# A change to a kernel

A Trainium2 kernel in raw Bass. Each change is traced through the code before it is run; then its result is given, and at the end why.

## The inputs

From the reference program:

~~~python
D_MODEL = 1024
BATCH = 1
SEQ = 512
DEPTH = 2
DEC_BATCH = 8
DEC_SEQ = 8
PAST_LEN = 2048
PAGE_SIZE = 128
N_A_LAYERS = DEPTH // 2
N_B_LAYERS = DEPTH - N_A_LAYERS
D_FF = 2816
EXPAND = 2
D_INNER = EXPAND * D_MODEL
SSM_HEAD_DIM = 64
SSM_HEADS = D_INNER // SSM_HEAD_DIM
SSM_GROUPS = 4
SSM_D_STATE = 128
CONV_WIDTH = 4
CONV_DIM = D_INNER + 2 * SSM_GROUPS * SSM_D_STATE
D_IN_PROJ = D_INNER + CONV_DIM + SSM_HEADS
SSD_CHUNK = 128
WINDOW = 128
ATT_HEAD_DIM = 64
N_Q_HEADS = D_MODEL // ATT_HEAD_DIM
N_KV_HEADS = 4
Q_PER_KV = N_Q_HEADS // N_KV_HEADS
NORM_EPS = 1e-5
kernel_name = 'hybrid_ssd_swa_yoco_step'
_drawn_inputs = setup_inputs
def setup_inputs(seed: int = 0) -> dict:
    key = jax.random.key(seed)
    ks = iter(jax.random.split(key, 32))
    f32 = jnp.float32
    def nrm(shape, scale):
        return jax.random.normal(next(ks), shape, f32) * scale
    def gain(shape):
        return 1.0 + 0.05 * jax.random.normal(next(ks), shape, f32)
    dt0 = jnp.exp(jax.random.uniform(next(ks), (N_A_LAYERS, SSM_HEADS), f32,
                                     math.log(1e-3), math.log(1e-1)))
    return {
        'x_prompt': nrm((BATCH, SEQ, D_MODEL), 1.0),
        'x_sample': nrm((DEC_BATCH, DEC_SEQ, D_MODEL), 1.0),
        'state_ssm': nrm((N_A_LAYERS, DEC_BATCH, SSM_HEADS, SSM_HEAD_DIM, SSM_D_STATE), 0.1),
        'state_conv': nrm((N_A_LAYERS, DEC_BATCH, CONV_WIDTH - 1, CONV_DIM), 1.0),
        'cache_k_win': nrm((DEC_BATCH, WINDOW, N_KV_HEADS, ATT_HEAD_DIM), 1.0),
        'cache_v_win': nrm((DEC_BATCH, WINDOW, N_KV_HEADS, ATT_HEAD_DIM), 1.0),
        'ffn1_norm': gain((DEPTH, D_MODEL)),
        'ffn1_w_gu': nrm((DEPTH, D_MODEL, 2 * D_FF), D_MODEL ** -0.5),
        'ffn1_w_down': nrm((DEPTH, D_FF, D_MODEL), D_FF ** -0.5),
        'mix_norm': gain((DEPTH, D_MODEL)),
        'ffn2_norm': gain((DEPTH, D_MODEL)),
        'ffn2_w_gu': nrm((DEPTH, D_MODEL, 2 * D_FF), D_MODEL ** -0.5),
        'ffn2_w_down': nrm((DEPTH, D_FF, D_MODEL), D_FF ** -0.5),
        'ssm_w_in': nrm((N_A_LAYERS, D_MODEL, D_IN_PROJ), D_MODEL ** -0.5),
        'ssm_conv_w': jax.random.uniform(next(ks), (N_A_LAYERS, CONV_WIDTH, CONV_DIM), f32, -0.5, 0.5),
        'ssm_conv_b': nrm((N_A_LAYERS, CONV_DIM), 0.02),
        'ssm_dt_bias': dt0 + jnp.log(-jnp.expm1(-dt0)),
        'ssm_a_log': jnp.log(jax.random.uniform(next(ks), (N_A_LAYERS, SSM_HEADS), f32, 1.0, 16.0)),
        'ssm_d': gain((N_A_LAYERS, SSM_HEADS)),
        'ssm_gate_norm': gain((N_A_LAYERS, D_INNER)),
        'ssm_w_out': nrm((N_A_LAYERS, D_INNER, D_MODEL), D_INNER ** -0.5),
        'kv_norm': gain((D_MODEL,)),
        'w_kv': nrm((D_MODEL, 2 * N_KV_HEADS * ATT_HEAD_DIM), D_MODEL ** -0.5),
        'attn_w_q': nrm((N_B_LAYERS, D_MODEL, N_Q_HEADS * ATT_HEAD_DIM), D_MODEL ** -0.5),
        'attn_sinks': nrm((N_B_LAYERS, N_Q_HEADS), 0.5),
        'attn_w_o': nrm((N_B_LAYERS, N_Q_HEADS * ATT_HEAD_DIM, D_MODEL), (N_Q_HEADS * ATT_HEAD_DIM) ** -0.5),
        'final_norm': gain((D_MODEL,)),
    }
def setup_inputs(seed=0):
    import zlib
    import numpy as np
    out = dict(_drawn_inputs(seed))
    spreads = {}
    factors = {'ffn2_norm': 2.807, 'attn_sinks': 3.584}
    for name, (base, spread) in spreads.items():
        noise = np.random.default_rng([zlib.crc32(name.encode()), seed]).standard_normal(out[name].shape)
        drawn = base * np.exp(spread * noise) if base else spread * noise
        out[name] = __import__('jax').numpy.asarray(drawn.astype(out[name].dtype))
    for name, factor in factors.items():
        out[name] = (out[name] * factor).astype(out[name].dtype)
    return out
~~~

## The kernel

This version passes the check below. Parts that the changes do not touch are left out, as marked.

~~~python
from contextlib import ExitStack
import numpy as np
import concourse.bass as bass
from concourse import mybir
F32 = mybir.dt.float32
F32R = mybir.dt.float32r
ALU = mybir.AluOpType
ACT = mybir.ActivationFunctionType
P = 128
D_MODEL, D_FF = 1024, 2816
SEQ, DEC_BATCH, DEC_SEQ = 512, 8, 8
S = DEC_BATCH * DEC_SEQ
T = SEQ + S
HALF = T // 2
NK = D_MODEL // P
NF = D_FF // P
# ... lines 17 to 20 left out
L = 128
# ... lines 22 to 49 left out
PLAN = unit_plan()
# ... lines 51 to 60 left out
FFN = ("gu0", "gu1", "gu2", "gu3")
PLAIN = 3
SEVEN = NF - PLAIN
# ... lines 64 to 80 left out
Y_ORDER = EARLY + tuple(t for t in range(NX) if t not in EARLY)
# ... lines 82 to 92 left out
def build(nc, w, x_in, params, consts, att_consts, dt_params, conv_state, ssm_state, ssm_state_t, cache_kt, cache_v,
          cache_kv, y_out, ssm_p_out, ssm_s_out, conv_p_out, conv_s_out, kwin_p_out, vwin_p_out, kv_kept_out,
          kv_new_out, cum_rows):
    with ExitStack() as ctx:
# ... lines 97 to 120 left out
        part = ffn("part", [P, 3, HALF])
        silu = ffn("silu", [P, T])
        up = part[:, 0:2, :]
# ... lines 124 to 200 left out
        psum = ctx.enter_context(nc.psum_tensor("psum", [P, 8, 512], F32))
        acc = psum[:, 0:4, :]
        nrm = psum[:, 4:6, :]
        bank = [psum[:, b, :] for b in range(8)]
        def sem(name):
            return ctx.enter_context(nc.semaphore(name))
# ... lines 207 to 209 left out
        product = sem("product")
        p1_kept = sem("p1_kept")
        part_ready = sem("part_ready")
# ... lines 213 to 232 left out
        h_lo = sem("h_lo")
# ... lines 234 to 243 left out
        conv_saved = sem("conv_saved")
        cleared = sem("cleared")
        dt_act = sem("dt_act")
        dt_dve = sem("dt_dve")
        dt_turned = sem("dt_turned")
        dt_kept = sem("dt_kept")
        b_turned, cb_done = sem("b_turned"), sem("cb_done")
        b_kept = sem("b_kept")
        cb_kept = sem("cb_kept")
        bm_ready = sem("bm_ready")
        z_tanh, z_ready = sem("z_tanh"), sem("z_ready")
        x_turned = sem("x_turned")
        cum_done, cum_kept, rows_stored = sem("cum_done"), sem("cum_kept"), sem("rows_stored")
        a_loaded = sem("a_loaded")
        gap_ready, e_ready, e2_ready = sem("gap_ready"), sem("e_ready"), sem("e2_ready")
        xdt_ready, xdd_ready = sem("xdt_ready"), sem("xdd_ready")
        m_ready = sem("m_ready")
        s_ready, ss_ready = sem("s_ready"), sem("ss_ready")
        h_step = sem("h_step")
        h0_loaded, h0t_loaded = sem("h0_loaded"), sem("h0t_loaded")
        h0_decayed = sem("h0_decayed")
        ss_final = sem("ss_final")
        decay_ready = sem("decay_ready")
        ssd_done = sem("ssd_done")
        skip_ready = sem("skip_ready")
        ys_raw, ys_kept = sem("ys_raw"), sem("ys_kept")
        y_step = sem("y_step")
        ysq, gsum_step = sem("ysq"), sem("gsum_step")
        hp_stored, hs_stored = sem("hp_stored"), sem("hs_stored")
        cnew_stored = sem("cnew_stored")
        gnorm_sum = sem("gnorm_sum")
        gvar, grstd = sem("gvar"), sem("grstd")
        yn_ready, y_hi, y_lo = sem("yn_ready"), sem("y_hi"), sem("y_lo")
        y_stored = sem("y_stored")
        def out_of(pair):
            return acc[:, 2 * pair:2 * pair + 2, 0:HALF]
        def halves(ap):
            return ap.rearrange("p (a n) -> p a n", a=2)
        def tiles_of(t):
            return lambda k: t[:, k, :]
        def hid(i):
            return hidA[:, i, :] if i < PLAIN else hidA[:, i - NF + NA, :] if i >= NF - PLAIN else hidB[:, i - PLAIN, :]
# ... lines 286 to 292 stand in the diff
            s, at = (PLAN[ph] + (p - 3) // 2) % 2, (p - 3) % 2 * NK // 2 * P
            own = slice(at, at + NK // 2 * P)
            return whi[s][:, own], wlo[s][:, own], op_raw[1 + s][:, own]
        def quarters(ph, g):
            gate, up = (wraw[RAW[PLAN[ph] + 2 * g + u]] for u in range(2))
            cut = NK // 2 * P
            return gate[:, 0:cut], gate[:, cut:2 * cut], up[:, 0:cut], up[:, cut:2 * cut]
        def raw_wait(engine, n, step=0):
            engine.wait_ge(raw_loaded[RAW[n]], 16 * LOADS[n] + step)
        kv_turned = sem("kv_turned")
        kv_kept = sem("kv_kept")
        scores_done = sem("scores_done")
        soft = sem("soft")
        p_exp = sem("p_exp")
        den = sem("den")
        p_ready = sem("p_ready")
        p_turned, pt_ready = sem("p_turned"), sem("pt_ready")
        pv_done = sem("pv_done")
        o_hi, o_lo = sem("o_hi"), sem("o_lo")
        qsam_ready = sem("qsam_ready")
        ksam_ready = sem("ksam_ready")
        ssc_done = sem("ssc_done")
        ssoft = sem("ssoft")
        sp_exp, sden, sp_ready = sem("sp_exp"), sem("sden"), sem("sp_ready")
        sn_ready, sp_turned, spt_ready, spn_ready, spv_done = sem("sn_ready"), sem("sp_turned"), sem("spt_ready"), sem("spn_ready"), sem("spv_done")
        kcache_loaded, vsam_loaded = sem("kcache_loaded"), sem("vsam_loaded")
        att_loaded, att_cleared = sem("att_loaded"), sem("att_cleared")
        win_stored, new_stored, cache_moved = sem("win_stored"), sem("new_stored"), sem("cache_moved")
        block = ctx.enter_context(nc.Block())
        def column(at, c, stride=1):
            return prm[:, at + c * stride:at + c * stride + 1] if isinstance(c, int) else prm[:, bass.ds(c * stride + at, 1)]
        def att_col(at, head):
            return attc[:, at + head:at + head + 1] if isinstance(head, int) else attc[:, bass.ds(head + at, 1)]
        def sample_out(kp):
            return bank[1 + 2 * kp][:, 0:256].rearrange("p (b g t) -> p g b t", b=DEC_BATCH, g=QH // KVH)
        def sample_of(t, kp):
            return t[:, kp:NK:2, SEQ:T].rearrange("p g (b t) -> p g b t", b=DEC_BATCH)
        @block.sync
        def _(sp):
            sp.dma_start(wraw[0][:], w[0]).then_inc(raw_loaded[0], 16)
            for k in range(NK):
                sp.dma_start(x[:, k, :], x_in[:, k, :]).then_inc(x_loaded[k], 16)
                if k == 1:
                    sp.dma_start(wraw[1][:], w[1]).then_inc(raw_loaded[1], 16)
            def stream(a, b):
                pairs = (b - a) // 2
                with sp.Fori(0, pairs) as i:
# ... lines 340 to 347 left out
            def gate_up(ph):
                n, before = PLAN[ph], FFN.index(ph) * SEVEN
# ... lines 350 to 360 left out
                with sp.Fori(0, (NF - PLAIN - 2) // 2) as i:
                    for b in range(2):
                        sp.wait_ge(op_lo, 14 * i + 7 * (before + b + 1))
# ... lines 364 to 366 left out
                sp.wait_ge(op_lo, 7 * (before + SEVEN - 2))
                for u in range(2):
                    load(n + 2 * NF - 2 + u)
                sp.wait_ge(op_lo, 7 * (before + SEVEN - 1))
# ... lines 371 to 375 left out
            for half in range(2):
                cols = slice(half * HALF, (half + 1) * HALF)
                for i, (a, b) in enumerate(Y_PARTS):
                    sp.wait_ge(y_ready, len(Y_PARTS) * half + i + 1)
                    sp.dma_start(y_out[:, a:b, cols], ybuf[:, a:b, cols]).then_inc(y_stored, 16)
# ... lines 381 to 387 left out
        def _(pe):
            def unit(n, step, width, pair, hi, lo, k0, start, stop, k_wait=None, norm_after=None, used=None, middle=None):
# ... lines 390 to 392 left out
                for k in range(width):
                    if k_wait is not None:
                        pe.wait_ge(k_wait[0], k_wait[1] + k + 1)
                    products = ((whi, hi), (whi, lo), (wlo, hi))
                    for i, (wt, m) in enumerate(products):
                        for half in range(2):
                            last = pe.matmul(acc[:, 2 * pair + half, 0:HALF], wt[s][:, k * P:(k + 1) * P],
# ... lines 400 to 402 left out
                    if used is not None and k < width - 1:
                        last.then_inc(used, 1)
                    if norm_after is not None and k == (5 if norm_after else 1):
                        norm(norm_after)
                    if middle is not None and k == 1:
# ... lines 408 to 413 left out
            def first_unit():
                for i, (wt, m, w_ready, x_ready) in enumerate(((whi, xhi, weights_hi, xg_hi), (whi, xlo, weights_hi, xg_lo),
                                                               (wlo, xhi, weights_lo, xg_hi))):
                    pe.wait_ge(w_ready, 1)
                    for k in range(NK):
                        pe.wait_ge(x_ready, k + 1)
                        for half in range(2):
                            last = pe.matmul(acc[:, half, 0:HALF], wt[0][:, k * P:(k + 1) * P],
# ... lines 422 to 424 left out
            def half_unit(n, step, pair, part, rhs=(xhi, xlo)):
                s = n % 2
                if part == 0:
                    pe.wait_ge(weights_lo, n + step + 1)
                for k in range(4 * part, 4 * part + 4):
                    for i, (wt, m) in enumerate(((whi, rhs[0]), (whi, rhs[1]), (wlo, rhs[0]))):
                        for half in range(2):
                            last = pe.matmul(acc[:, 2 * pair + half, 0:HALF], wt[s][:, k * P:(k + 1) * P],
                                             m[:, k, half * HALF:(half + 1) * HALF],
                                             start=k == 0 and i == 0, stop=k == NK - 1 and i == 2)
                if part == 1:
                    last.then_inc(units_done, 1)
            def norm(e):
                pe.wait_ge(sumsq, NK * (e + 1))
                if e == 0:
                    pe.wait_ge(c_loaded, 16)
                for half in range(2):
                    last = pe.matmul(nrm[:, half, 0:HALF], cst[:, C_ONES:C_ONES + P], sqsum[:, half * HALF:(half + 1) * HALF],
                                     start=True, stop=True)
                last.then_inc(norm_sum, 1)
            def last_norm(half):
                cols = slice(half * HALF, (half + 1) * HALF)
                pe.wait_ge(sumsq, NK * NORM["final"] + NK - 1)
                pe.matmul(nrm[:, half, 0:HALF], cst[:, C_ONES:C_ONES + P], sqsum[:, cols], start=True, stop=False)
                pe.wait_ge(last_square, half + 1)
                pe.matmul(nrm[:, half, 0:HALF], cst[:, C_ONES:C_ONES + P], sq[:, cols], start=False,
                          stop=True).then_inc(norm_sum, 1)
            def last_tile(n, pair, widths):
                unit(n, 0, widths[0], pair, tiles_of(hhi), hlo, 0, True, False)
                for half in range(2):
                    for a in (1, 2):
                        s = (n + a) % 2
                        if half == 0:
                            pe.wait_ge(weights_lo, n + a + 1)
                        for k in range(widths[a]):
                            for i, (wt, m) in enumerate(((whi, tiles_of(hhi)), (whi, hlo), (wlo, tiles_of(hhi)))):
                                last = pe.matmul(acc[:, 2 * pair + half, 0:HALF], wt[s][:, k * P:(k + 1) * P],
                                                 m(UNIT * a + k)[:, half * HALF:(half + 1) * HALF],
                                                 start=False, stop=a == 2 and k == widths[2] - 1 and i == 2)
                            if half == 1 and a == 1 and k == 4:
                                last_norm(0)
                    last.then_inc(half_done, 1)
                last_norm(1)
# ... lines 468 to 482 stand in the diff
                            pe.wait_ge(b_lo, 7 * f + p + 1)
                        pe.wait_ge(op_lo, 7 * i + (7 * before + count))
                    ready(0, 1)
                    if not first or before:
                        pe.wait_ge(p1_kept, i + before)
                    times(0)
                    ready(1, 2)
                    if not first or before:
# ... lines 491 to 498 stand in the diff
                        pe.wait_ge(h_ready, NF * f + PLAIN)
                    times(3)
# ... lines 501 to 510 stand in the diff
                        if n + 2 * g + u == 0:
                            first_unit()
                            continue
                        unit(n + 2 * g + u, 0, NK, (m + u) % 2, tiles_of(xhi), tiles_of(xlo), 0, True, True,
# ... lines 515 to 522 stand in the diff
                def body(i, first=False):
                    for d in range(2):
                        pe.wait_ge(evicted, m + 2 * i + d + 1)
                        for a, width in enumerate(widths):
                            by_tile = first and d == 0
                            if not (kwise or by_tile):
                                pe.wait_ge(ready, before + UNIT * a + width)
                            unit(n + per * d + a, 2 * per * i, width, (m + d) % 2, hi, lo, UNIT * a, a == 0,
                                 a == per - 1, (ready, before + UNIT * a) if by_tile else None)
                if not kwise and not done:
                    body(0, True)
                with pe.Fori(1, NK // 2 - 1 if last else NK // 2) as i:
                    body(i)
                if last:
                    at = 2 * per * (NK // 2 - 1)
                    pe.wait_ge(evicted, m + NK - 1)
                    for a, width in enumerate(widths):
                        unit(n + at + a, 0, width, m % 2, hi, lo, UNIT * a, a == 0, a == per - 1)
                    pe.wait_ge(evicted, m + NK)
                    last_tile(n + at + per, (m + 1) % 2, widths)
            def key_value():
                n, m = PLAN["kv"], TILE["kv"]
                for c in range(4):
                    pe.wait_ge(evicted, m + c + 1)
                    unit(n + c, 0, NK, (m + c) % 2, tiles_of(xhi), tiles_of(xlo), 0, True, True,
                         (xg_lo, NK * XG["kv"]) if c == 0 else None, norm_after=NORM["kv"] if c == 0 else None,
                         used=xg_used if c == 3 else None)
            def b_and_c():
                pe.wait_ge(evicted, TILE["dt"] + 1)
                unit(PLAN["dt"], 0, NK, 0, tiles_of(xhi), tiles_of(xlo), 0, True, True, (xg_lo, NK * XG["dt"]), norm_after=NORM["dt"])
                for c in range(2 * GROUPS):
                    pe.wait_ge(evicted, TILE["bc"] + c + 1)
                    half_unit(PLAN["bc"] + c, 0, (c + 1) % 2, 0)
                    if c == 6:
                        turn_dt()
                    if c == 7:
                        b_c_product(0)
                    half_unit(PLAN["bc"] + c, 0, (c + 1) % 2, 1)
            def b_c_product(g):
                pe.wait_ge(conv_done, 2 * (GROUPS + g) + 2)
                if g == 1:
                    pe.wait_ge(cum_kept, 5)
                if g:
# ... lines 566 to 570 left out
                for c in range(NC):
                    cols = slice(c * L, (c + 1) * L)
                    pe.matmul(bank[7][:, cols], BT[:, g, cols], CT[:, g, cols], start=True, stop=True)
# ... lines 574 to 619 left out
            def outputs(p, g):
# ... lines 621 to 635 left out
                for c in range(NC):
                    cols = slice(c * L, (c + 1) * L)
                    for h, rows in enumerate(both):
                        pe.matmul(bank[7][rows, cols], xdt[:, c, rows], E[p % 2][:, h, cols], start=True, stop=True)
# ... lines 640 to 643 left out
            def heads():
                n, m = PLAN["xz"], TILE["xz"]
                def body(p, g, first=False, more=True, stats=None):
# ... lines 647 to 664 left out
                    if stats is not None:
# ... lines 666 to 679 left out
            def out_products(d, first, end):
                n = PLAN["out"] + 2 * (first // NK) + d
                pe.wait_ge(weights_lo, n + 1)
                for i in range(first, end):
                    pe.wait_ge(y_lo, i + 1)
                    t, cols = Y_ORDER[i], slice(i % NK * P, (i % NK + 1) * P)
                    for a, (wt, y) in enumerate(((whi, yhi), (whi, ylo), (wlo, yhi))):
                        for half in range(2):
                            last = pe.matmul(acc[:, 2 * d + half, 0:HALF], wt[n % 2][:, cols],
# ... lines 689 to 711 left out
            def turn_keys_values():
                pe.wait_ge(evicted, TILE["q"] + 2)
                for c in range(2):
                    for b in range(NC):
                        pe.transpose(psum[:, 2 + b // 2, (b % 2) * 256 + c * P:(b % 2) * 256 + (c + 1) * P],
# ... lines 717 to 721 left out
            def scores(j, kp):
                pe.wait_ge(evicted, TILE["q"] + j + 3)
                for c in range(NC):
# ... lines 725 to 727 left out
                    for h in range(2):
                        rows = slice(HD * h, HD * (h + 1))
                        last = pe.matmul(psum[:, 2 + 2 * h + lo_col // 512, lo_col % 512:lo_col % 512 + (keys.stop - keys.start)],
# ... lines 731 to 733 left out
            def turn_probs(j, h, b):
# ... lines 735 to 739 left out
                for t in range(2 * NC - 1):
                    last = pe.transpose(psum[:, b + t // 4, (t % 4) * P:(t % 4 + 1) * P],
# ... lines 742 to 752 left out
            def attention():
# ... lines 754 to 769 left out
                with pe.Fori(1, QH // KVH) as g:
                    body(g, 0)
                    body(g, 1)
            def sample_scores():
# ... lines 774 to 777 left out
                for b in range(DEC_BATCH):
                    for kv in range(KVH):
                        last = pe.matmul(psum[32 * kv:32 * kv + 32, (1, 3, 7)[b // 3], (b % 3) * KS:(b % 3 + 1) * KS],
# ... lines 781 to 783 left out
            def o_products(d, half, ks, first=False, end=False):
                n = PLAN["o"] + d
                pe.wait_ge(weights_lo, n + 1)
                for k in ks:
                    pe.wait_ge(o_lo, k + 1 if half == 0 else NK + k % 2 + 1)
                    for i, (wt, src) in enumerate(((whi, ohi), (whi, olo), (wlo, ohi))):
                        last = pe.matmul(acc[:, 2 * d + half, 0:HALF], wt[n % 2][:, k * P:(k + 1) * P],
# ... lines 791 to 793 left out
            def turn_samples():
                for part in range(2):
                    pe.wait_ge(sp_ready, part + 1)
                    for b in range(4 * part, 4 * part + 4):
                        last = pe.transpose(bank[4 + part][:, (b % 4) * P:(b % 4 + 1) * P], psam[:, b, 0:WINDOW], ident)
# ... lines 799 to 855 left out
        def _(act):
# ... lines 857 to 864 left out
                act.activation(xhi[:, k, :], x[:, k, :], ACT.Copy, scale=prm[:, gain + k:gain + k + 1] if isinstance(k, int)
                               else prm[:, bass.ds(k + gain, 1)]).then_inc(xg_hi, 1)
            def rms(e):
                act.wait_ge(norm_sum, e + 1)
                if e:
                    act.wait_ge(evicted, LAST_SCALED[e])
                act.activation(halves(rstd[:]), nrm[:, :, 0:HALF], ACT.Ln, scale=1.0 / D_MODEL, bias=eps[:]).then_inc(log_ready, 1)
                act.wait_ge(log_ready, e + 1)
                act.activation(rstd[:], rstd[:], ACT.Exp, scale=-0.5).then_inc(rstd_ready, 1)
            def gate_up(ph, with_norm=True):
                n, m, f = PLAN[ph], TILE[ph], FFN.index(ph)
                before = f * SEVEN
                def b_high(p):
                    act.wait_ge(b_raw, 12 * f + (4, 9, 11, 8, 10, 8, 12)[p])
                    act.activation(Bhi[:, p, :, :], Braw[:, p, :, :], ACT.Copy).then_inc(b_hi, 1)
                def raw_high(p, quarter):
                    act.activation(operand(ph, p)[0], quarter, ACT.Copy).then_inc(op_hi, 1)
                def sum_high(p, i, which):
                    act.wait_ge(op_sum, 4 * i + (4 * before + which))
                    hi, _, raw = operand(ph, p)
                    act.activation(hi, raw, ACT.Copy).then_inc(op_hi, 1)
                def plain_silu(g):
                    act.wait_ge(evicted, m + 2 * g + 3)
                    act.activation(silu[:], silu[:], ACT.Silu).then_inc(silu_ready, 1)
                def hidden_hi(i):
                    act.activation(hhi[:, i, :], hid(i), ACT.Copy).then_inc(h_hi, 1)
                def seven(i, g, step, last=False):
                    a11, a12, a21, a22 = quarters(ph, g + 1) if not last else [None] * 4
                    act.wait_ge(product, 7 * i + (7 * before + 1))
                    act.wait_ge(h_ready, i + (NF * f + PLAIN))
                    act.activation(part[:, 0, :], of_p[0], ACT.Copy).then_inc(p1_kept, 1)
                    if last:
                        hidden_hi(0)
                        hidden_hi(1)
                        act.wait_ge(product, 7 * i + (7 * before + 2))
                        hidden_hi(2)
                        hidden_hi(3)
                        act.wait_ge(product, 7 * i + (7 * before + 3))
                        hidden_hi(4)
                        hidden_hi(5)
                    else:
                        raw_wait(act, n + 2 * g + 2, step)
# ... lines 907 to 912 stand in the diff
                        hidden_hi(6)
                        hidden_hi(7)
                        act.wait_ge(product, 7 * i + (7 * before + 5))
# ... lines 916 to 922 stand in the diff
                    if last:
                        for k in range(9, 12):
                            hidden_hi(k)
                        act.wait_ge(product, 7 * i + (7 * before + 7))
                        first_down(1)
                        for k in range(12, NF):
                            if k == NF - 1:
                                act.wait_ge(h_ready, NF * (f + 1))
                            hidden_hi(k)
                    else:
                        sum_high(5, i + 1, 4)
                        act.wait_ge(product, 7 * i + (7 * before + 7))
                        raw_wait(act, n + 2 * g + 3, step)
                        raw_high(6, a22)
                def first_down(u):
                    k = n + 2 * NF + u
                    raw_wait(act, k)
                    act.activation(whi[k % 2][:], wraw[RAW[k]][:], ACT.Copy).then_inc(weights_hi, 1)
                if with_norm and ph != "gu0":
                    rms(NORM[ph])
                split_hi(n + 2, 0)
                if ph == "gu0":
                    rms(NORM[ph])
                plain_silu(0)
                split_hi(n + 3, 0)
                b_high(B11)
                split_hi(n + 4, 0)
                plain_silu(1)
                b_high(T1)
                b_high(T2)
                split_hi(n + 5, 0)
                b_high(B21)
                b_high(T3)
                b_high(B22)
                if not with_norm:
                    b_high(T4)
                plain_silu(2)
                a11, a12, a21, a22 = quarters(ph, PLAIN)
                raw_wait(act, n + 2 * PLAIN)
                raw_high(0, a11)
                act.wait_ge(units_done, n + 2 * PLAIN - 1)
                raw_high(3, a12)
# ... lines 965 to 972 left out
                raw_high(6, a22)
                act.sem_inc(weights_hi, 2 * SEVEN)
                with act.Fori(0, (SEVEN - 3) // 2) as j:
                    for b in range(2):
                        seven(2 * j + b, PLAIN + b, 16 * j)
                for i in range(SEVEN - 3, SEVEN):
                    seven(i, PLAIN + i, 0, last=i == SEVEN - 1)
            def last_gained(k, cols=slice(0, T)):
                act.activation(ybuf[:, k, cols], x[:, k, cols], ACT.Copy,
                               scale=prm[:, G_FINAL + k:G_FINAL + k + 1] if isinstance(k, int)
                               else prm[:, bass.ds(k + G_FINAL, 1)]).then_inc(y_gained, 1)
            def residual(ph, per, gain, last=False, kwise=False):
                n, m = PLAN[ph], TILE[ph]
                def body(i, splits=2 * per, skip=0):
                    for d in range(2):
# ... lines 988 to 990 left out
                        if gain is not None:
# ... lines 992 to 998 left out
                with act.Fori(1 if kwise else 0, NK // 2 - 1) as i:
# ... lines 1000 to 1025 left out
            def softplus(part):
                s1, e, u, ln, r = dts
                if part == 0:
# ... lines 1029 to 1083 left out
            def heads():
                n = PLAN["xz"]
                def body(p, first=False, more=True, stats=None):
# ... lines 1087 to 1093 left out
                    if more:
# ... lines 1095 to 1098 left out
                        if stats is not None:
# ... lines 1100 to 1139 left out
            def group_log(g, b):
                act.wait_ge(gnorm_sum, g + 1)
                act.activation(gsum[:, g, :], psum[:, b:b + 2, :].rearrange("p b n -> p (b n)")[:, 0:T], ACT.Ln,
# ... lines 1143 to 1170 left out
            def attention():
                n, m = PLAN["q"], TILE["q"]
                def copy_probs(j, heads=2):
                    for h in range(heads):
                        act.wait_ge(p_turned, 2 * j + h + 1)
                        act.wait_ge(pv_done, j)
                        act.activation(PT[:, h, :, :].rearrange("p t q -> p (t q)"),
                                       psum[:, 6:8, :].rearrange("p b n -> p (b n)")[:, 0:(2 * NC - 1) * P],
# ... lines 1179 to 1192 left out
                def body(g, kp, first=False):
                    j = 2 * g + kp
                    if first:
                        act.wait_ge(kv_turned, 1)
                        act.activation(VT[:].rearrange("p b v -> p (b v)").rearrange("p (a n) -> p a n", a=2), psum[:, 2:4, :],
# ... lines 1198 to 1215 left out
                with act.Fori(1, QH // KVH) as g:
# ... lines 1217 to 1227 left out
            def sample_attention():
                for part in range(2):
                    act.wait_ge(sp_turned, part + 1)
                    act.activation(PTs[:, 4 * part:4 * part + 4, :].rearrange("p b r -> p (b r)"), bank[4 + part],
# ... lines 1232 to 1262 left out
            for half in range(2):
                cols = slice(half * HALF, (half + 1) * HALF)
                act.wait_ge(x_last, half + 1)
                act.activation(sq[:, cols], x[:, NK - 1, cols], ACT.Square).then_inc(last_square, 1)
                last_gained(NK - 1, cols)
                act.wait_ge(norm_sum, NORM["final"] + half + 1)
                act.activation(rstd[:, cols], nrm[:, half, 0:HALF], ACT.Ln, scale=1.0 / D_MODEL,
                               bias=eps[:]).then_inc(log_ready, 1)
                act.wait_ge(log_ready, NORM["final"] + half + 1)
                act.activation(rstd[:, cols], rstd[:, cols], ACT.Exp, scale=-0.5).then_inc(rstd_ready, 1)
        @block.vector
        def _(dve):
# ... lines 1275 to 1290 left out
            def gate_up(ph, gain, with_norm=True):
                n, m, f = PLAN[ph], TILE[ph], FFN.index(ph)
                before = f * SEVEN
# ... lines 1294 to 1305 left out
                def low(p, i, count, quarter=None):
                    dve.wait_ge(op_hi, 7 * i + (7 * before + count))
# ... lines 1308 to 1310 left out
                    dve.tensor_tensor(lo, raw if quarter is None else quarter, hi.bitcast(F32),
                                      ALU.subtract).then_inc(op_lo, 1)
                def total_wait(i, count):
                    dve.wait_ge(op_sum, 4 * i + (4 * before + count))
# ... lines 1315 to 1329 left out
                def gather(i, out, p, other, count=None):
                    if count is not None:
                        dve.wait_ge(part_ready, 7 * i + (7 * before + count))
                    dve.tensor_tensor(out, of_p[p], other, ALU.add).then_inc(part_ready, 1)
                def done(i, p):
                    dve.wait_ge(product, 7 * i + (7 * before + p))
                def seven(i, g, step, out, last=False):
                    a11, a12, a21, a22 = quarters(ph, g + 1) if not last else [None] * 4
                    done(i, 2)
                    if last:
                        hidden_lo(0)
                    else:
                        raw_wait(dve, n + 2 * g + 2, step)
                        raw_wait(dve, n + 2 * g + 3, step)
                        op_total(1, a21, a22, ALU.add)
                    done(i, 3)
                    dve.wait_ge(p1_kept, i + (before + 1))
                    gather(i, part[:, 1, :], 2, part[:, 0, :])
                    gather(i, part[:, 2, :], 1, part[:, 1, :], 1)
                    if last:
                        hidden_lo(1)
                    else:
                        low(0, i + 1, 1, a11)
                        total_wait(i + 1, 1)
                        op_total(2, raw_of(1), a11, ALU.subtract)
                    done(i, 4)
                    gather(i, silu[:, 0:HALF], 3, part[:, 0, :])
                    if last:
                        hidden_lo(2)
                    else:
                        low(1, i + 1, 2)
                        low(3, i + 1, 4, a12)
                    done(i, 5)
                    gather(i, part[:, 0, :], 4, part[:, 1, :], 3)
                    gather(i, part[:, 1, :], 1, part[:, 0, :], 4)
                    if last:
                        split_lo(n + 2 * NF, 0)
                        hidden_lo(3)
                    else:
                        op_total(4, a11, a21, ALU.subtract)
                    done(i, 6)
                    gather(i, silu[:, HALF:T], 5, part[:, 2, :], 2)
                    if last:
                        hidden_lo(4)
                        hidden_lo(5)
                    else:
                        total_wait(i + 1, 2)
                        op_total(5, a12, raw_of(2), ALU.subtract)
# ... lines 1378 to 1384 stand in the diff
                    if last:
                        for k in range(6, NF):
                            if k == 9:
                                split_lo(n + 2 * NF + 1, 0)
                            if k == 17:
                                split_lo(n + 2 * NF + 2, 0)
                            hidden_lo(k)
                    else:
                        low(5, i + 1, 6)
                        low(6, i + 1, 7, a22)
                if ph == "gu0":
                    split_lo(n + 2, 0)
                if with_norm:
                    rms(NORM[ph])
                plain_gate(0)
                if ph != "gu0":
                    split_lo(n + 2, 0)
                if with_norm:
                    for k in range(6):
                        normed(k, gain)
                plain_up(0)
                split_lo(n + 3, 0)
                plain_hidden(0)
                if with_norm:
                    normed(6, gain)
                    normed(7, gain)
                b_sum(T1, T4, B11, 8)
                b_sum(T3, B22, T4, 8)
                plain_gate(1)
                split_lo(n + 4, 0)
                b_sum(T2, B22, T1, 9)
                b_sum(T4, B21, T2, 11)
                b_low(B11)
                plain_up(1)
                split_lo(n + 5, 0)
                plain_hidden(1)
                b_low(T1)
                b_low(T2)
                b_low(B21)
                plain_gate(2)
                b_low(T3)
                b_low(B22)
                if not with_norm:
                    b_low(T4)
                a11, a12, a21, a22 = quarters(ph, PLAIN)
# ... lines 1430 to 1436 left out
                low(3, 0, 2, a12)
# ... lines 1438 to 1440 left out
                op_total(5, a12, raw_of(2), ALU.subtract)
# ... lines 1442 to 1449 left out
                dve.sem_inc(evicted, 2 * SEVEN)
                dve.sem_inc(weights_lo, 2 * SEVEN)
                with dve.Fori(0, (SEVEN - 3) // 2) as j:
                    for b in range(2):
                        seven(2 * j + b, PLAIN + b, 16 * j, hidB[:, 2 * j + b, :])
                for i in range(SEVEN - 3, SEVEN):
                    seven(i, PLAIN + i, 0, hid(PLAIN + i), last=i == SEVEN - 1)
            def residual(ph, per, gain, q, scale=None, last=False, kwise=False):
                n, m = PLAN[ph], TILE[ph]
                def body(i, first=False, splits=2 * per, skip=0):
                    for d in range(2):
                        for a in range(per - 1):
                            if skip <= per * d + a < splits:
                                split_lo(n + 2 + per * d + a, 2 * per * i)
                            if a == 0 and not (first and d == 0) and gain is not None:
# ... lines 1465 to 1468 left out
                        if scale is None:
# ... lines 1470 to 1475 left out
                        if per == 1 and not (first and d == 0) and gain is not None:
                            gained_lo(2 * i + d - 1, gain, q)
                body(0, True, skip=2 if kwise else 1 if per == 3 else 0)
                with dve.Fori(1, NK // 2 - 1) as i:
# ... lines 1480 to 1484 left out
                if gain is not None:
                    gained_lo(NK - 1, gain, q)
            def last_tiles(n, per, scale):
# ... lines 1488 to 1494 left out
                for half in range(2):
                    cols = slice(half * HALF, (half + 1) * HALF)
                    dve.wait_ge(half_done, half + 1)
                    dve.scalar_tensor_tensor(x[:, NK - 1, cols], acc[:, 2 + half, 0:HALF], scale, x[:, NK - 1, cols], ALU.mult,
# ... lines 1499 to 1503 left out
            def scale_out(part, half):
                a, b = Y_PARTS[part]
                cols = slice(half * HALF, (half + 1) * HALF)
                dve.wait_ge(y_gained, b if b < NK else NK + half)
                dve.wait_ge(rstd_ready, NORM["final"] + half + 1)
                dve.tensor_tensor(ybuf[:, a:b, cols], ybuf[:, a:b, cols], rstd[:, cols].unsqueeze(1).to_broadcast([P, b - a, HALF]),
# ... lines 1510 to 1567 left out
            def evict_dt():
                dve.wait_ge(units_done, PLAN["dt"] + 1)
                dve.tensor_tensor(halves(dts[0][:]), psum[0:HEADS, 0:2, 0:HALF],
                                  halves(rstd[0:HEADS, :]), ALU.mult).then_inc(evicted, 1)
            def softplus(part):
                s1, e, u, ln, r = dts
                if part == 0:
# ... lines 1575 to 1600 left out
            def heads():
# ... lines 1602 to 1664 left out
                def body(p, g, first=False, more=True):
# ... lines 1666 to 1678 left out
                    dve.tensor_tensor(h0s[:].rearrange("p b n -> p (b n)").rearrange("p (a n) -> p a n", a=2), psum[:, 3:5, :],
# ... lines 1680 to 1751 left out
            def attention():
                n, m = PLAN["q"], TILE["q"]
                def softmax_in(g, kp):
                    for h in range(2):
# ... lines 1756 to 1758 left out
                        flat = psum[:, 2 + 2 * h:4 + 2 * h, :].rearrange("p b n -> p (b n)")
# ... lines 1760 to 1803 left out
                with dve.Fori(1, QH // KVH - 1) as g:
# ... lines 1805 to 1811 left out
                dve.tensor_copy(PT[:, 1, :, :].rearrange("p t q -> p (t q)"),
                                psum[:, 4:6, :].rearrange("p b n -> p (b n)")[:, 0:(2 * NC - 1) * P]).then_inc(pt_ready, 1)
# ... lines 1814 to 1828 left out
            def sample_weights():
                for part in range(2):
                    own = slice(4 * part, 4 * part + 4)
                    dve.wait_ge(sp_exp, 4 * part + 5)
                    dve.tensor_tensor(srsum[:, own], srsum[:, own], sesink[:, own], ALU.add).then_inc(sden, 1)
                    dve.wait_ge(sden, 2 * part + 1)
                    dve.reciprocal(srden[:, own], srsum[:, own]).then_inc(sden, 1)
                    dve.wait_ge(sden, 2 * part + 2)
                    dve.tensor_tensor(psn[:, 32 * part:32 * part + 32].rearrange("p (b t) -> p b t", b=4), psam[:, own, WINDOW:KS],
# ... lines 1838 to 1878 left out
        def _(pool):
            def squares(e, first_tile, tiles=NK):
# ... lines 1881 to 1890 left out
                with pool.Fori(1, tiles) as k:
# ... lines 1892 to 1916 left out
            def heads():
                m = TILE["xz"]
                def body(p, g, first=False, more=True, finish=()):
                    pool.wait_ge(e2_ready, 2 * p + 2)
                    pool.wait_ge(h0_loaded, 16 * p + 16)
                    for part in range(2):
                        pool.wait_ge(weights_lo, PLAN["xz"] + 2 * p + 4 + (part if more else 0))
                        own = slice(4 * part, 4 * part + 4)
                        last = SEQ + DEC_SEQ * (4 * part + 1) - 1
# ... lines 1926 to 1990 left out
            def attention():
# ... lines 1992 to 2006 left out
                with pool.Fori(0, NK) as j:
# ... lines 2008 to 2047 left out
    I = {k: np.asarray(v) for k, v in inputs.items()}
# ... lines 2049 to 2125 left out
~~~

## The check

Each version is built for the chip and then run in the instruction-level simulator with its race detector on. The run must end, and the outputs must be finite and agree with the reference within bounds. A version can fail by a data race, a semaphore race, a deadlock, NaN or inf, wrong values, a read of memory that it has not written, or a refusal by the build. The simulator fills memory that was never written with NaN and refuses most reads of bytes that still belong to an earlier tile.

## Change 1, to the kernel above

~~~diff
--- before.py
+++ after.py
@@ -286,7 +286,7 @@
         def hlo(i):
             return hloA[:, i, :] if i < PLAIN else hloA[:, i - NF + NA, :] if i >= NF - PLAIN else hloB[:, i - PLAIN, :]
         B11, T1, T2, B21, T3, B22, T4 = range(7)
-        of_p = [psum[:, b, 0:HALF] for b in (4, 5, 6, 7, 2, 3, 6)]
+        of_p = [psum[:, b, 0:HALF] for b in (4, 5, 6, 7, 2, 3, 0, 6)]
         def operand(ph, p):
             if p < 3:
                 return ophi_own[:, p, :], oplo_own[:, p, :], op_raw[0][:, p, :]
@@ -468,15 +468,15 @@
             def gate_up(ph, with_norm=True):
                 n, m, f = PLAN[ph], TILE[ph], FFN.index(ph)
                 before = f * SEVEN
-                def times(p):
+                def times(p, to=None):
                     hi, lo, _ = operand(ph, p)
                     for k in range(NK // 2):
                         cols = slice(k * P, (k + 1) * P)
                         for i, (wt, m) in enumerate(((hi, Bhi), (hi, Blo), (lo, Bhi))):
-                            last = pe.matmul(of_p[p], wt[:, cols], m[:, p, k, :], start=k == 0 and i == 0,
+                            last = pe.matmul(of_p[p if to is None else to], wt[:, cols], m[:, p, k, :], start=k == 0 and i == 0,
                                              stop=k == NK // 2 - 1 and i == 2)
                     last.then_inc(product, 1)
-                def seven(i, first=False):
+                def seven(i, first=False, last=False):
                     at = before + i
                     def ready(p, count):
                         if first:
@@ -491,8 +491,6 @@
                         pe.wait_ge(part_ready, 7 * i + (7 * before - 2))
                     times(1)
                     ready(2, 4)
-                    if not first or before:
-                        pe.wait_ge(part_ready, 7 * i + 7 * before)
                     times(2)
                     ready(3, 4)
                     if first:
@@ -501,10 +499,13 @@
                     ready(4, 5)
                     times(4)
                     ready(5, 6)
+                    if not first or before:
+                        pe.wait_ge(part_ready, 7 * i + (7 * before - 1))
                     times(5)
                     ready(6, 7)
-                    pe.wait_ge(part_ready, 7 * i + (7 * before + 1))
-                    times(6)
+                    if not first or before:
+                        pe.wait_ge(part_ready, 7 * i + (7 * before + last))
+                    times(6, 7 if last else 6)
                 for g in range(PLAIN):
                     for u in range(2):
                         pe.wait_ge(evicted, m + 2 * g + u + 1)
@@ -515,8 +516,9 @@
                              (xg_lo, NK * XG[ph]) if g == 0 and u == 0 else None,
                              norm_after=NORM[ph] if g == 0 and with_norm and u == (ph == "gu0") else None)
                 seven(0, True)
-                with pe.Fori(1, SEVEN) as i:
+                with pe.Fori(1, SEVEN - 1) as i:
                     seven(i)
+                seven(SEVEN - 1, last=True)
                 pe.sem_inc(units_done, 2 * SEVEN)
             def residual(ph, widths, hi, lo, ready, before, kwise=False, done=0, last=False):
                 n, m, per = PLAN[ph], TILE[ph], len(widths)
@@ -907,6 +909,8 @@
                         raw_high(0, a11)
                         sum_high(1, i + 1, 1)
                         sum_high(2, i + 1, 2)
+                        act.wait_ge(product, 7 * i + (7 * before + 4))
+                        raw_high(3, a12)
                     act.wait_ge(part_ready, 7 * i + (7 * before + 3))
                     act.activation(silu[:, 0:HALF], silu[:, 0:HALF], ACT.Silu).then_inc(gate_half, 1)
                     if last:
@@ -916,7 +920,6 @@
                         first_down(0)
                         hidden_hi(8)
                     else:
-                        raw_high(3, a12)
                         sum_high(4, i + 1, 3)
                     act.wait_ge(part_ready, 7 * i + (7 * before + 6))
                     act.activation(silu[:, HALF:T], silu[:, HALF:T], ACT.Silu).then_inc(gate_half, 1)
@@ -1378,7 +1381,7 @@
                         low(2, i + 1, 3)
                         low(4, i + 1, 5)
                     done(i, 7)
-                    gather(i, part[:, 0, :], 6, part[:, 0, :], 5)
+                    gather(i, part[:, 0, :], 7 if last else 6, part[:, 0, :], 5)
                     dve.wait_ge(gate_half, 2 * i + (2 * before + 2))
                     dve.wait_ge(part_ready, 7 * i + (7 * before + 7))
                     dve.tensor_tensor(halves(out), halves(silu[:]), up, ALU.mult).then_inc(h_ready, 1)
~~~

### Trace

1. The diff, in order.
 - `of_p`: the bank list gains an entry. Index 6 moves from bank 6 to bank 0, and a new index 7 names bank 6.
 - `times(p, to=None)`: the destination bank can be chosen apart from the operand. `seven` gains `last`.
 - `seven` on PE: the wait `part_ready >= 7i + 7*before` ahead of `times(2)` goes.
 - A wait for `7*before - 1` is added ahead of `times(5)`. The wait ahead of `times(6)` becomes `7*before + last`, skipped when `first and not before`; the call is `times(6, 7 if last else 6)`.
 - The PE loop becomes `Fori(1, SEVEN - 1)` plus a separate `seven(SEVEN - 1, last=True)`.
 - ACT: `raw_high(3, a12)` moves ahead of the first half silu, behind a new wait on `product`.
 - DVE: the seventh `gather` reads index 7 in the last step, otherwise 6.

2. Count of `part_ready` per step, from the DVE's `seven`. The seven gathers, in order, read of_p indices 2, 1, 3, 4, 1, 5, and then 6 (7 when last). In banks that is: first 6, second 5, third 7, fourth 2, fifth 5, sixth 3, seventh 0 (6 when last). Bank 4 is read by ACT, counted by `p1_kept`. The step ends at 7(i+1).

3. Is bank 6 safe without the wait ahead of `times(2)`? In a middle step, say i=5, before=0, `times(1)` has already waited `part_ready >= 33`. Step 4's first gather, the only reader of bank 6 now, is number 29. Number 35, the seventh gather, reads bank 0. So the removed wait guarded only a reader that has moved to bank 0, and 33 covers bank 6.

4. What else did the removed wait cover? It stood before `times(2)` to `times(6)`, so each bank needs its own check at i=5. Bank 7 (`times(3)`): last reader is gather 31, covered by 33. Bank 2 (`times(4)`): gather 32, covered by 33. Bank 3 (`times(5)`): gather 34, not covered by 33, but the added wait is `35 - 1 = 34`. Bank 0 (`times(6)`): gather 35, and the wait with last=False is 35. Each bank closes with the exact count.

5. Does a count prove that a named gather finished? Only DVE increments `part_ready`, and the Trainium skill's PSUM page states that the VectorE queue is strict FIFO and that an update attached to an engine instruction fires on its completion. The increments are attached to the gathers, so count 34 means the sixth gather has been done.

6. First trip of a phase. With before=0 all three waits are skipped: can `times(6)` write bank 0 while a plain tile there is still being read? Plain tiles use pairs `(m + u) % 2`, banks 0 to 3. Ahead of `times(3)` stands `pe.wait_ge(h_ready, NF * f + PLAIN)`, so all three plain hidden tiles are finished, and each is the product of an evicted gate and an evicted up. PE is past that wait when it reaches `times(6)`, so bank 0 is free. The same line already served banks 2 and 3.

7. First trip with before=19: `times(2)` writes bank 6, which the previous phase's last step read in gather 7. The wait at `times(1)` is only 131, and gather 7 was 133. Is that a hole? The units of this phase first wait `evicted` at `m + 2g + u + 1`, which includes tiles evicted after the previous loop, in the phase's residual. DVE evicted those after it had itself waited `part_ready >= 7*i + (7*before + 7)` for the last product. PE is therefore ordered after gather 7. It closes.

8. Last step, i=18, before=0. `times(6, 7)` writes bank 6. Its reader in this step is gather 1, number 127, and the wait is 126+1 = 127. DVE's gather 7 then reads `of_p[7]`, bank 6, behind `done(i, 7)`. Writer and reader name the same bank. For i=17 PE uses index 6 from the `Fori` and DVE uses index 6, since DVE sets `last` only at `SEVEN - 1`. Both agree on every trip: 0, then 1 to 17, then 18, nineteen in all.

9. Why a separate bank at the end: the residual's first unit may write banks 0 and 1 as soon as `h_lo` reaches 1, and `evicted` was pre-incremented by `2*SEVEN`, so it does not guard bank 0. The last reader of bank 0 is gather 7 of i=17, number 126, and PE waited for 127 before `times(6, 7)`. Bank 0 is free by then. Were the first residual pair the other one, it would touch banks 2 and 3, for which the order at the phase end is what it was: the old wait ahead of `times(6)` was also +1. TILE's values are left out; the change does not alter that order.

10. Accumulation. `times` uses `start` only at k=0, i=0, and each bank holds one open group. In bank 0 the p6 group is written whole between guarded reads. The PSUM page says `first_mm` clears bits over the whole bank and quadrants; nothing else is open in bank 0 then.

11. ACT's moved `raw_high(3, a12)` overwrites the high operand of p=3 in `whi`, which `times(3)` of step i reads. The new wait `product >= 7i + 7*before + 4` is the count after `times(3)`, so that read is over. DVE's `low(3)` of the earlier step also read this buffer, but `ready(3, 4)` made PE wait on its `op_lo`, so product 4 implies it. The source a12 sits in the gate raw tile, already awaited by `raw_wait(act, n + 2 * g + 2, step)`.

12. Could the order of `op_hi` change meaning? Old order: 0, 1, 2, 3, 4, 5, 6. New: the same, since only the silu slid past. `low(3, i + 1, 4, a12)` still waits for count 4.

13. Does the new ACT wait close a cycle? Product 4 of step i needs `op_lo` to 4 for step i, issued in the prior step, and bank waits up to gather 5 of step i-1. None needs ACT work placed after this point. `sum_high(2)` waits `op_total(2)`, which needs `done(i, 3)`, `p1_kept` and `op_hi` 1, all produced earlier by ACT or PE. The later silu waits on gather 3, which needs only product 4. No loop forms; PE's new waits at `times(5)` and `times(6)` refer to step i-1.

14. `part` and `silu` with PE running further ahead: PE does not touch them. ACT's copy to `part[:, 0, :]` still waits `h_ready` for step i-1. `product` has PE as its only printed incrementer, so overshoot of a `wait_ge` is harmless.

15. Weighing. No printed line leaves an access unordered. The riskiest new access is `times(6)` writing bank 0, in the first trip against the plain tiles and later against gather 7; the `h_ready` wait and `7 * before + last` close these. The forecast is that the version passes.

Verdict before the run: it passes the check (chance of passing: 92 in 100).

### Result

The version passed the check.

## Why change 1 passed

A near version failed with a data race:

~~~text
PsumBankConflict: PSUM bank conflict (core 0): PE WRITE(psum) and the earlier DVE READ(psum) both use PSUM bank 0, partitions 0-31, and nothing orders them: the earlier instruction is DVE instruction #417 and engine PE is only synchronized with DVE instructions through #412.
Prior Instruction I-13067 : DVE TensorTensor wait:S[part_ready]>=131 out=[dt.float32@part_71_set:[[864, 128], [1, 288]]] in=[dt.float32@psum_set:[[4096, 128], [1, 288]], dt.float32@part_71_set:[[864, 128], [1, 288]]] op=AluOpType.add  update:S[part_ready]++1
[cut]
~~~

From that version to this one:

~~~diff
--- before.py
+++ after.py
@@ -287,5 +287,5 @@
             return hloA[:, i, :] if i < PLAIN else hloA[:, i - NF + NA, :] if i >= NF - PLAIN else hloB[:, i - PLAIN, :]
         B11, T1, T2, B21, T3, B22, T4 = range(7)
-        of_p = [psum[:, b, 0:HALF] for b in (4, 5, 6, 7, 2, 3, 0)]
+        of_p = [psum[:, b, 0:HALF] for b in (4, 5, 6, 7, 2, 3, 0, 6)]
         def operand(ph, p):
             if p < 3:
@@ -469,13 +469,13 @@
                 n, m, f = PLAN[ph], TILE[ph], FFN.index(ph)
                 before = f * SEVEN
-                def times(p):
+                def times(p, to=None):
                     hi, lo, _ = operand(ph, p)
                     for k in range(NK // 2):
                         cols = slice(k * P, (k + 1) * P)
                         for i, (wt, m) in enumerate(((hi, Bhi), (hi, Blo), (lo, Bhi))):
-                            last = pe.matmul(of_p[p], wt[:, cols], m[:, p, k, :], start=k == 0 and i == 0,
+                            last = pe.matmul(of_p[p if to is None else to], wt[:, cols], m[:, p, k, :], start=k == 0 and i == 0,
                                              stop=k == NK // 2 - 1 and i == 2)
                     last.then_inc(product, 1)
-                def seven(i, first=False):
+                def seven(i, first=False, last=False):
                     at = before + i
                     def ready(p, count):
@@ -505,6 +505,6 @@
                     ready(6, 7)
                     if not first or before:
-                        pe.wait_ge(part_ready, 7 * i + 7 * before)
-                    times(6)
+                        pe.wait_ge(part_ready, 7 * i + (7 * before + last))
+                    times(6, 7 if last else 6)
                 for g in range(PLAIN):
                     for u in range(2):
@@ -517,6 +517,7 @@
                              norm_after=NORM[ph] if g == 0 and with_norm and u == (ph == "gu0") else None)
                 seven(0, True)
-                with pe.Fori(1, SEVEN) as i:
+                with pe.Fori(1, SEVEN - 1) as i:
                     seven(i)
+                seven(SEVEN - 1, last=True)
                 pe.sem_inc(units_done, 2 * SEVEN)
             def residual(ph, widths, hi, lo, ready, before, kwise=False, done=0, last=False):
@@ -1381,5 +1382,5 @@
                         low(4, i + 1, 5)
                     done(i, 7)
-                    gather(i, part[:, 0, :], 6, part[:, 0, :], 5)
+                    gather(i, part[:, 0, :], 7 if last else 6, part[:, 0, :], 5)
                     dve.wait_ge(gate_half, 2 * i + (2 * before + 2))
                     dve.wait_ge(part_ready, 7 * i + (7 * before + 7))
~~~

The easiest place to break is the phase's end. In the last step hidden tiles are consumed early: `hidden_lo(0)` runs after `done(i, 2)`, and `split_lo(n + 2 * NF, 0)` precedes the sixth gather. The `residual` can thus start its first tile before the seventh gather, and the `evicted` count was already raised by `2 * SEVEN`.

The near version put the seventh product in bank 0 on every trip. Its message names a DVE add with `wait:S[part_ready]>=131`: 7*18 + 5, so i = 18, before = 0, the seventh gather. PE was synchronized through #412 and the read is #417. The PE instruction is cut; likely it is the residual's first unit. If each helper is one instruction, #412 is that `split_lo`.

This version's last step uses `times(6, 7 if last else 6)` and `gather(i, part[:, 0, :], 7 if last else 6, part[:, 0, :], 5)`, so it uses bank 6. The final reader of bank 0 is then gather 126 of i = 17, and PE has waited `7 * i + (7 * before + last)` = 127, which also frees bank 6 from gather 127.

The rule, from the message: PE and DVE accesses to one PSUM bank and partitions must be ordered. The skill's PSUM page says such an overlap raises `PSUM_COLLISION` on the chip; not run there. The kernel before the change read the seventh product from bank 6.

The trace in hindsight. The forecast was right. Step 9, with step 8's 127, decided it; the near run's message, with the PE instruction cut, fits its early residual.

Step 3: "guarded only a reader that has moved to bank 0" is false. The removed wait, 35 at i = 5, also covered gather 34 on bank 3; step 4 recounts this. Step 13: gather 3 "needs only product 4" is false. Queued ahead on DVE are `p1_kept`, the raw loads and `op_hi` 1 of the next step, all earlier ACT work or DMA, so no cycle. The same step's "PE's new waits at `times(5)` and `times(6)` refer to step i-1" is false on the last trip: there the wait ahead of `times(6, 7)` is 127, gather 1 of step 18 itself. That gather follows product 3 of the same step, which PE has already issued, so again no cycle.

Step 9's "as soon as `h_lo` reaches 1" is likely incomplete: #412 fits a later weights wait, in left-out lines of `unit`. Steps 7 and 9 lean on TILE and step 6 on `plain_hidden`, all left out. The pass settles these orders for the simulator only.

To carry over. When a product moves to a PSUM bank that the next phase also uses, check the last trip: whether the next phase's first write there waits for that trip's final read, or whether the trip uses another bank.
